# A change to a kernel

A Trainium2 kernel in raw Bass. Each change is traced through the code before it is run; then its result is given, and at the end why.

## The inputs

From the reference program:

~~~python
D_MODEL = 1024
BATCH = 1
SEQ = 2048
DEPTH = 1
CHUNK = 64
HEAD_DIM = 64
EPS = 1e-6
SWA_Q_HEADS = 8
SWA_KV_HEADS = 2
SWA_GROUP = SWA_Q_HEADS // SWA_KV_HEADS
WINDOW = 128
WINDOW_CHUNKS = WINDOW // CHUNK
SB_HEADS = 8
SB_BLOCK = 128
NUM_BUCKETS = 32
MAX_DISTANCE = 128
N_GROUPS = 4
EXPERTS_PER_GROUP = 8
N_EXPERTS = N_GROUPS * EXPERTS_PER_GROUP
TOP_K = 2
D_EXPERT = 512
ROW_BLOCK = 128
A_Q_WIDTH = SWA_Q_HEADS * HEAD_DIM
A_KV_WIDTH = SWA_KV_HEADS * HEAD_DIM
B_WIDTH = SB_HEADS * HEAD_DIM
N_BRANCH = 2
IN_WIDTHS = [A_Q_WIDTH, A_KV_WIDTH, A_KV_WIDTH, B_WIDTH, B_WIDTH, B_WIDTH, N_BRANCH * D_MODEL]
IN_WIDTH = sum(IN_WIDTHS)
IN_SPLITS = [int(v) for v in np.cumsum(IN_WIDTHS)[:-1]]
kernel_name = "hybrid_swa_stickbreak_hmoe_block"
_drawn_inputs = setup_inputs
def setup_inputs(seed: int = 0) -> dict:
    key = jax.random.key(seed)
    ks = jax.random.split(key, 20)
    f32 = jnp.float32
    nrm = lambda k, shape, scale: jax.random.normal(k, shape, f32) * scale
    return {
        "x": nrm(ks[0], (BATCH, SEQ, D_MODEL), 1.0),
        "norm_mix_g": 1.0 + nrm(ks[1], (DEPTH, D_MODEL), 0.02),
        "w_in": nrm(ks[2], (DEPTH, D_MODEL, IN_WIDTH), D_MODEL ** -0.5),
        "b_gate": nrm(ks[3], (DEPTH, N_BRANCH * D_MODEL), 0.02),
        "qa_norm_g": 1.0 + nrm(ks[4], (DEPTH, HEAD_DIM), 0.02),
        "ka_norm_g": 1.0 + nrm(ks[5], (DEPTH, HEAD_DIM), 0.02),
        "sinks": nrm(ks[6], (DEPTH, SWA_Q_HEADS), 0.5),
        "rel_bias_table": nrm(ks[7], (NUM_BUCKETS, SWA_Q_HEADS), 0.1),
        "w_proj_a": nrm(ks[8], (DEPTH, A_Q_WIDTH, D_MODEL), A_Q_WIDTH ** -0.5),
        "w_proj_b": nrm(ks[9], (DEPTH, B_WIDTH, D_MODEL), B_WIDTH ** -0.5),
        "w_out": nrm(ks[10], (DEPTH, D_MODEL, D_MODEL), D_MODEL ** -0.5),
        "norm_ffn_g": 1.0 + nrm(ks[11], (DEPTH, D_MODEL), 0.02),
        "w_group": nrm(ks[12], (DEPTH, D_MODEL, N_GROUPS), D_MODEL ** -0.5),
        "b_group": nrm(ks[13], (DEPTH, N_GROUPS), 0.01),
        "w_router": nrm(ks[14], (DEPTH, D_MODEL, N_EXPERTS), D_MODEL ** -0.5),
        "b_router": nrm(ks[15], (DEPTH, N_GROUPS, EXPERTS_PER_GROUP), 0.01),
        "w1": nrm(ks[16], (DEPTH, N_EXPERTS, D_MODEL, D_EXPERT), D_MODEL ** -0.5),
        "w3": nrm(ks[17], (DEPTH, N_EXPERTS, D_MODEL, D_EXPERT), D_MODEL ** -0.5),
        "w2": nrm(ks[18], (DEPTH, N_EXPERTS, D_EXPERT, D_MODEL), D_EXPERT ** -0.5),
    }
def setup_inputs(seed=0):
    import zlib
    import numpy as np
    out = dict(_drawn_inputs(seed))
    spreads = {}
    factors = {'b_gate': 5.142,
     'qa_norm_g': 8.0,
     'ka_norm_g': 7.195,
     'sinks': 8.0,
     'rel_bias_table': 3.117,
     'b_group': 14.067,
     'b_router': 4.218}
    for name, (base, spread) in spreads.items():
        noise = np.random.default_rng([zlib.crc32(name.encode()), seed]).standard_normal(out[name].shape)
        drawn = base * np.exp(spread * noise) if base else spread * noise
        out[name] = __import__('jax').numpy.asarray(drawn.astype(out[name].dtype))
    for name, factor in factors.items():
        out[name] = (out[name] * factor).astype(out[name].dtype)
    return out
~~~

## The kernel

This version passes the check below. Parts that the changes do not touch are left out, as marked.

~~~python
from contextlib import ExitStack
import numpy as np
import concourse.bass as bass
from concourse import mybir
F32 = mybir.dt.float32
F32R = mybir.dt.float32r
BF16 = mybir.dt.bfloat16
I32 = mybir.dt.int32
ACT = mybir.ActivationFunctionType
ALU = mybir.AluOpType
AX = mybir.AxisListType
P = 128
D = 1024
S = 2048
KD = D // P
NT = S // P
TC = 512
NC_ = S // TC
# ... lines 19 to 26 left out
NE = 32
GR = 4
EG = NE // GR
F = 512
KF = F // P
MAXB = 2 * S // P + NE
TRASH = S
OUT_ROWS = S + P
def passes3(nc, out, w_hi, w_lo, x_hi, x_lo, first, last):
    nc.tensor.matmul(out, w_hi, x_hi, start=first, stop=False)
# ... lines 37 to 39 left out
    def __init__(self, eng, sem, base=0):
        self.eng, self.sem, self.base, self.n = eng, sem, base, 0
# ... lines 42 to 45 left out
def norm_and_values(nc, x, g, ident_d, wv_d, hT_hi, hT_lo, vhl, stage, next_tiles, next_in, stored):
    with ExitStack() as c:
        sb = lambda n, s, d=F32: c.enter_context(nc.sbuf_tensor(n, s, d))
        used = []
        def sem(n):
            used.append(c.enter_context(nc.semaphore(n)))
            return used[-1]
# ... lines 53 to 108 left out
        def _(act):
            nc.scalar.preload_act_table(ACT.Sqrt)
            act.wait_ge(eps_set, 1)
            def square(n):
# ... lines 113 to 119 left out
                nc.scalar.activation(rms[:, v:v + 1], ssq[:, v:v + 1], ACT.Sqrt,
                                     scale=1.0 / D, bias=eps[:, :]).then_inc(rms_ready, 1)
# ... lines 122 to 146 left out
        def _(dve):
            def normalise(n):
# ... lines 149 to 156 left out
                nc.vector.scalar_tensor_tensor(h[:, v, :], xt[:, n % NX, :], rstd[:, v:v + 1], g_bc[:, :],
                                               ALU.mult, ALU.mult).then_inc(h_ready, 1)
            def take_lo(n):
                dve.wait_ge(hi_done, n + 1)
                t, cols = n // 4, slice(n % 4 * P, (n % 4 + 1) * P)
                nc.vector.tensor_tensor(hT_lo[t][:, :, cols], pt[:, n % 2, :, :], hT_hi[t][:, :, cols],
                                        ALU.subtract).then_inc(lo_done, 1)
            def split_wv(q):
                dve.wait_ge(wv_rounded, q + 1)
                nc.vector.tensor_tensor(wv_lo[:, 2 * q:2 * q + 2, :], wv[:, q % 2, :, :],
                                        wv_hi[:, 2 * q:2 * q + 2, :], ALU.subtract).then_inc(wv_split, 1)
            def split_v(n):
                dve.wait_ge(v_rounded, n + 1)
                nc.vector.tensor_tensor(vo[:, n % 2, :, 1, :], pv[:, n % 2, :, :], vo[:, n % 2, :, 0, :],
                                        ALU.subtract).then_inc(v_split, 1)
# ... lines 172 to 185 left out
        def _(pe):
# ... lines 187 to 194 left out
            def values(n):
# ... lines 196 to 198 left out
                t, rows = n // 4, slice(n % 4 * P, (n % 4 + 1) * P)
# ... lines 200 to 211 left out
def projection_and_banded_attention(nc, w_tiles, hT_hi, hT_lo, projF, qk_hi, qk_lo, hT_d, table, onehot, bias_z,
# ... lines 213 to 225 left out
    with ExitStack() as c:
        sb = lambda n, s, d=F32: c.enter_context(nc.sbuf_tensor(n, s, d))
        used = []
        def sem(n):
            used.append(c.enter_context(nc.semaphore(n)))
            return used[-1]
# ... lines 232 to 257 left out
        mx, negm, sneg = sb("ba_mx", [P, 8]), sb("ba_negm", [P, 8]), sb("ba_sneg", [P, 8])
# ... lines 259 to 289 left out
        def _(sp):
# ... lines 291 to 293 left out
            def store_unit(m):
                t, cols = tile_of(m), slice(m % NC_ * TC, (m % NC_ + 1) * TC)
                if m < FIRST:
                    sp.wait_ge(out_hi, m + 1)
                    sp.dma_start(projF[t, :, cols], o_hi[:, m % 2, :].bitcast(F32)).then_inc(stored[m % 2], 16)
                else:
                    sp.wait_ge(out_lo, m - FIRST + 1)
                    sp.dma_start(qk_hi[t - NF, :, cols], o_hi[:, m % 2, :].bitcast(F32)).then_inc(stored[m % 2], 16)
                    sp.dma_start(qk_lo[t - NF, :, cols], o_lo[:, m % 2, :].bitcast(F32)).then_inc(stored[m % 2], 16)
# ... lines 303 to 312 left out
            for h2 in range(2):
                half = slice(h2 * CHUNK, (h2 + 1) * CHUNK)
# ... lines 315 to 334 left out
        def _(pool):
            for half in range(2):
                pool.dma_start(tab[half * NB:(half + 1) * NB, :], table).then_inc(tab_in, 16)
# ... lines 338 to 343 left out
            pool.dma_start(bias_z.rearrange("h (i r) -> h i r", r=ZP),
                           line[:, :].unsqueeze(1).to_broadcast([8, CHUNK, ZP])).then_inc(line_stored, 16)
# ... lines 346 to 348 left out
            for h2 in range(2):
                half = slice(h2 * CHUNK, (h2 + 1) * CHUNK)
# ... lines 351 to 380 left out
        def _(act):
# ... lines 382 to 400 left out
            def rstd(n):
                act.wait_ge(ssq_done, n + 1)
                nc.scalar.activation(lnq[:, :, :], ps_q[:, :, :], ACT.Ln, scale=1.0 / HD,
                                     bias=eps[:, :]).then_inc(act_step, 1)
                nc.scalar.activation(lnk[:, :], ps_k, ACT.Ln, scale=1.0 / HD, bias=eps[:, :]).then_inc(act_step, 1)
# ... lines 406 to 408 left out
                nc.scalar.activation(rq[:, :, :], lnq[:, :, :], ACT.Exp, scale=-0.5).then_inc(act_step, 1)
                nc.scalar.activation(rk[:, :], lnk[:, :], ACT.Exp, scale=-0.5).then_inc(r_ready, 1)
# ... lines 411 to 462 left out
        def _(dve):
            chain = Chain(dve, dve_step)
            def tab_steps():
# ... lines 466 to 469 left out
                nc.vector.tensor_tensor(pair[NB:, :], tab[NB:, :], tab_hi[NB:, :], ALU.subtract).then_inc(tab_split, 1)
# ... lines 471 to 473 left out
            def split_w(t):
                dve.wait_ge(w_rounded, t + 1)
                nc.vector.tensor_tensor(wl[:, t % 2, :, :], w[:, t % 2, :, :], wh[:, t % 2, :, :],
                                        ALU.subtract).then_inc(w_split, 1)
            def take_low(m):
                if m >= FIRST:
                    dve.wait_ge(out_hi, m + 1)
                    nc.vector.tensor_tensor(o_lo[:, m % 2, :], ps[:, m % 2, :], o_hi[:, m % 2, :],
                                            ALU.subtract).then_inc(out_lo, 1)
                if m % NC_ == 1 and m >= NC_ and tile_of(m) + 1 < NTL:
                    split_w(tile_of(m) + 1)
            def norms(n):
# ... lines 486 to 489 left out
                for cc in range(2):
                    own = slice(cc * CHUNK, (cc + 1) * CHUNK)
                    nc.vector.scalar_tensor_tensor(qn[:, cc, :, :], q[:, u, :, own], gq[:, :],
                                                   rq[:, :, own], ALU.mult, ALU.mult)
                nc.vector.scalar_tensor_tensor(kn[:, :], k[:, u, :], gk[:, :], rk[:, :],
                                               ALU.mult, ALU.mult).then_inc(qk_ready, 1)
            def take_scores(n):
                dve.wait_ge(scored, n + 1)
                for g in range(2):
                    for cc in range(2):
                        b = bias_end if n == N - 1 and cc else bias
                        ins = nc.vector.scalar_tensor_tensor(
                            s[:, n % 2, cc, 2 * g:2 * g + 2, :], ps_s[:, g, cc, :, :], HD ** -0.5,
                            b[:, 2 * g:2 * g + 2, :], ALU.mult, ALU.add)
                ins.then_inc(s_ready, 1)
            def maxima(n):
                dve.wait_ge(s_ready, n + 1)
                sinks_all = sink[:, :, :].rearrange("p c t -> p (c t)")
                chain(nc.vector.tensor_reduce(mx[:, :], s[:, n % 2, :, :, :].rearrange("p c t s -> p (c t) s"),
                                              AX.X, ALU.max))
                chain(nc.vector.tensor_tensor(mx[:, :], mx[:, :], sinks_all, ALU.max))
                chain(nc.vector.tensor_scalar(negm[:, :], mx[:, :], -1.0, None, ALU.mult))
                nc.vector.tensor_tensor(sneg[:, :], negm[:, :], sinks_all, ALU.add).then_inc(max_ready, 1)
            def probs(n):
                dve.wait_ge(exp_done, n + 1)
                chain(nc.vector.tensor_tensor(den[:, :], rowsum[:, :], esink[:, :], ALU.add))
                chain(nc.vector.reciprocal(rden[:, :], den[:, :]))
                nc.vector.tensor_tensor(e[:, :, :], e[:, :, :],
                                        rden[:, :].unsqueeze(2).to_broadcast([P, 8, P]), ALU.mult) \
# ... lines 519 to 526 left out
            nc.vector.tensor_tensor(wl[:, 0, 0:KD // 2, :], w[:, 0, 0:KD // 2, :], wh[:, 0, 0:KD // 2, :],
                                    ALU.subtract).then_inc(first_split, 1)
            dve.wait_ge(w_rounded, 1)
            nc.vector.tensor_tensor(wl[:, 0, KD // 2:KD, :], w[:, 0, KD // 2:KD, :], wh[:, 0, KD // 2:KD, :],
                                    ALU.subtract).then_inc(w_split, 1)
# ... lines 532 to 563 left out
        def _(pe):
# ... lines 565 to 601 left out
            def scores(n):
# ... lines 603 to 605 left out
                for cc in range(2):
                    for pr in range(2):
                        for g in range(2):
                            rows = slice(g * HD, (g + 1) * HD)
# ... lines 610 to 659 left out
def stick_breaking_and_gates(nc, qk_hi, qk_lo, vhl, h0_hi, h0_lo, hT_d, w, w_in, wg_tiles, wg_d, b_gate, ident_d, neg_ident, mask_d,
# ... lines 661 to 665 left out
    OFF = [P * r if ch == g else 0 for _, g, ch, r in UNITS]
# ... lines 667 to 701 left out
    with ExitStack() as c:
        sb = lambda n, s, d=F32: c.enter_context(nc.sbuf_tensor(n, s, d))
        sem = lambda n: c.enter_context(nc.semaphore(n))
# ... lines 705 to 720 left out
        ps_y = c.enter_context(nc.psum_tensor("sb_psy", [P, TC], F32))
        ps_g = c.enter_context(nc.psum_tensor("sb_psg", [P, 2, TC], F32))
# ... lines 723 to 743 left out
        def _(sp):
            def load_head(h, cols=slice(0, S), parts=range(6)):
                u, t = h % 2, h // 2
                half = slice(u * HD, (u + 1) * HD)
                done = first_in if cols.stop == TC else head_in[u]
                whole = ((qs, 0, qk_hi, t), (qs, HD, qk_lo, t), (kh, 0, qk_hi, t + 4), (kh, HD, qk_hi, t + 4),
                         (kl, 0, qk_lo, t + 4), (kl, HD, qk_lo, t + 4))
                for i in parts:
                    dst, rows, src, tile = whole[i]
                    sp.dma_start(dst[rows:rows + HD, u, cols].bitcast(F32), src[tile, half, cols]).then_inc(done, 16)
# ... lines 754 to 785 left out
            load_head(0, slice(0, TC))
            sp.dma_start(bias[:, :], b_gate).then_inc(bias_in, 16)
            load_head(0, slice(TC, S))
# ... lines 789 to 830 left out
        def _(act):
            def sigmoids(j):
# ... lines 833 to 835 left out
                nc.scalar.activation(sig[:, j % 5, 0:width], z[:, j % 3, 0:width], ACT.Sigmoid, scale=HD ** -0.5)
                nc.scalar.activation(z[:, j % 3, 0:width], z[:, j % 3, 0:width], ACT.Sigmoid, scale=-HD ** -0.5) \
# ... lines 838 to 849 left out
            def take_gate(it):
# ... lines 851 to 856 left out
                nc.scalar.activation(go[:, it % 2, :], ps_g[:, it % 2, :], ACT.Sigmoid,
                                     bias=bias[:, n:n + 1]).then_inc(g_read, 1)
            def round_w(n, pc):
                part = slice(pc * KD // 2, (pc + 1) * KD // 2)
# ... lines 861 to 864 left out
                nc.scalar.copy(w_hi[:, n % 2, part, :], w[:, n % 2, part, :]).then_inc(w_rounded, 1)
            def take_y2(n):
# ... lines 867 to 869 left out
                nc.scalar.copy(y2[:, :], ps_y[HD:P, :]).then_inc(y2_done, 1)
# ... lines 871 to 890 left out
        def _(dve):
            def scan(j):
                _, g, ch, r = UNITS[j]
                width, first = TC - OFF[j], ch % 2 * TC + OFF[j]
# ... lines 895 to 902 left out
                nc.vector.tensor_tensor_scan(R[:, r, first + 1:first + width + 1], z[:, j % 3, 0:width],
                                             zeros[:, 0:width], start, ALU.mult, ALU.max).then_inc(scan_done, 1)
            def take_lo(j):
                q, r = divmod(j, 4)
                b0 = OFF[j] // P
                part = (slice(None), q % 2, slice(b0, 4), slice(r * P, (r + 1) * P))
                unit(dve, hi_done, j)
                nc.vector.tensor_tensor(aT_lo[part], ps_t[:, j % 2, b0 * P:TC].rearrange("p (b s) -> p b s", s=P),
                                        aT_hi[part], ALU.subtract).then_inc(lo_done, 1)
            def take_y(n):
# ... lines 913 to 915 left out
                nc.vector.tensor_tensor(y[:, n % 2, :], ps_y[0:HD, :], y2[:, :], ALU.add).then_inc(y_read, 1)
            def split_w(n, pc):
                part = slice(pc * KD // 2, (pc + 1) * KD // 2)
                dve.wait_ge(w_rounded, 2 * n + pc + 1)
                nc.vector.tensor_tensor(w_lo[:, n % 2, part, :], w[:, n % 2, part, :], w_hi[:, n % 2, part, :],
                                        ALU.subtract).then_inc(w_split, 1)
# ... lines 922 to 944 left out
        def _(pool):
# ... lines 946 to 952 left out
            for j in range(NU):
                _, g, ch, r = UNITS[j]
                width, first = TC - OFF[j], ch % 2 * TC + OFF[j]
                unit(pool, scan_done, j)
                nc.gpsimd.tensor_tensor(sig[:, j % 5, 0:width], sig[:, j % 5, 0:width],
                                        R[:, r, first:first + width], ALU.mult).then_inc(a_done, 1)
        @block.tensor
        def _(pe):
            def scores(j):
# ... lines 962 to 970 left out
                cols = slice(ch * TC + OFF[j], (ch + 1) * TC)
                t = 4 * g + r
                q_t = qs[:, u, P * t:P * (t + 1)]
                nc.tensor.matmul(z[:, j % 3, 0:width], q_t, kh[:, u, cols], start=True, stop=False)
                if ch == g:
                    nc.tensor.matmul(z[:, j % 3, 0:P], nident[:, :], mask[:, :], start=False, stop=False)
                nc.tensor.matmul(z[:, j % 3, 0:width], q_t, kl[:, u, cols], start=False, stop=True) \
# ... lines 978 to 985 left out
            def product(q):
# ... lines 987 to 995 left out
                for b in range(3, -1, -1):
                    cols = slice(0, (b + 1) * P if ch == g else TC)
                    for part in (aT_hi, aT_lo):
                        last = nc.tensor.matmul(ps_y[:, cols], v[:, u, 4 * ch + b, :], part[:, q % 2, b, cols],
                                                start=ch == g and b == 3 and part is aT_hi,
                                                stop=ch == NC_ - 1 and b == 0 and part is aT_lo)
                last.then_inc(quad_done, 1)
            def gate_group(m):
# ... lines 1004 to 1015 left out
                last = passes3(nc, ps_g[:, it % 2, :], w_hi[:, it % 2, k, :], w_lo[:, it % 2, k, :],
# ... lines 1017 to 1030 left out
def merge_and_output_projection(nc, yaT, ybT, gates, wp_tiles, wo_d, x, g2, wr_d, ident_d, h2_d, out, logits, cst_d, cst, b_all, b_bc,
# ... lines 1032 to 1034 left out
    NO = D // P
    NR = GR + NE
# ... lines 1037 to 1040 left out
    READ = [2 + n * 5 // 4 for n in range(NO + 1)]
    def piece(wp, wo, i):
        return wp[:, i, :, :].rearrange("p k c -> p (k c)") if i < NO else wo[:, i - NO, :]
    with ExitStack() as c:
        sb = lambda n, s, d=F32: c.enter_context(nc.sbuf_tensor(n, s, d))
        sem = lambda n: c.enter_context(nc.semaphore(n))
# ... lines 1047 to 1080 left out
        def _(sp):
# ... lines 1082 to 1128 left out
            sp.dma_start(cst[:, :], cst_d).then_inc(routing_in, 16)
# ... lines 1130 to 1137 left out
        def _(pool):
            nc.gpsimd.memset(eps[:, :], EPS).then_inc(prep, 1)
            pool.wait_ge(w_split, NW - 2)
            for n in range(NT):
                here = slice(n * P, (n + 1) * P)
# ... lines 1143 to 1155 left out
        def _(act):
# ... lines 1157 to 1175 left out
            def norm(n):
# ... lines 1177 to 1182 left out
                nc.scalar.activation(rms[:, :], ssq[:, :], ACT.Sqrt, scale=1.0 / D, bias=eps[:, :]).then_inc(rms_ready, 1)
            def take_h2T(n, hf):
# ... lines 1185 to 1187 left out
                part = slice(hf * KD // 2, (hf + 1) * KD // 2)
                nc.scalar.copy(h2T[:, part, :], ps_t[:, part, :]).then_inc(h2T_ready, 1)
# ... lines 1190 to 1217 left out
        def _(dve):
            def split_w(i):
                dve.wait_ge(w_rounded, i + 1)
                nc.vector.tensor_tensor(piece(wp_lo, wo_lo, i), rows[i % NS], piece(wp_hi, wo_hi, i),
                                        ALU.subtract).then_inc(w_split, 1)
            def split_y(ch, br):
                dve.wait_ge(y_rounded, 2 * ch + br + 1)
                src = y_first if (ch, br) == (0, 1) else y[:, :, :]
                nc.vector.tensor_tensor(y_lo[:, br, :, :], src, y_hi[:, br, :, :], ALU.subtract).then_inc(y_split, 1)
            def weigh(u):
# ... lines 1228 to 1230 left out
                nc.vector.tensor_tensor(ga[:, v, :, :], ps_m[:, u % 3, :, :], ga[:, v, :, :], ALU.mult).then_inc(weighted, 1)
                dve.wait_ge(weighted, u + 1)
                nc.vector.tensor_tensor(ga[:, v, 0, :], ga[:, v, 0, :], ga[:, v, 1, :], ALU.add).then_inc(m_ready, 1)
            def split_m(u):
                ch, n = divmod(u, NO)
                dve.wait_ge(m_rounded, u + 1)
                nc.vector.tensor_tensor(m_lo[:, ch % 2, n, :], ga[:, u % NGS, 0, :], m_hi[:, ch % 2, n, :],
                                        ALU.subtract).then_inc(m_split, 1)
            def norm(n):
                dve.wait_ge(mm_done, n + 1)
                dve.wait_ge(x_in, (n + 1) * 16)
                nc.vector.tensor_tensor(x1, ps[:, :], x1, ALU.add).then_inc(x1_done, 1)
# ... lines 1243 to 1245 left out
                nc.vector.scalar_tensor_tensor(h2, x1, rstd[:, :], g_bc[:, :], ALU.mult, ALU.mult).then_inc(h2_ready, 1)
            def take_logits(n):
# ... lines 1248 to 1250 left out
                nc.vector.tensor_tensor(logits[:, n, :], ps_l[:, 0:NR], b_bc[:, :], ALU.add).then_inc(l_read, 1)
# ... lines 1252 to 1265 left out
            for ch in range(NCH):
# ... lines 1267 to 1269 left out
                for v in range(2):
                    n = 2 * ch + v
                    norm(n)
                    if ch + 1 < NCH:
                        first = (ch + 1) * NO + 4 * v
                        for u in range(first, first + 4):
                            weigh(u)
                            if u > first:
                                split_m(u - 1)
                            if u == first + 1 and n:
                                take_logits(n - 1)
                        split_m(first + 3)
# ... lines 1282 to 1285 left out
        def _(pe):
# ... lines 1287 to 1299 left out
            def half(n, hf):
                ch, part = n // 2, slice(n % 2 * P, (n % 2 + 1) * P)
                cols = slice(hf * TC, (hf + 1) * TC)
                if hf == 0 and n:
                    pe.wait_ge(x1_done, n)
                for k in range(KD):
# ... lines 1306 to 1309 left out
                    last = passes3(nc, ps[:, cols], m_hi[:, ch % 2, k, part], m_lo[:, ch % 2, k, part],
                                   wo_hi[:, k, cols], wo_lo[:, k, cols], k == 0, k == KD - 1)
# ... lines 1312 to 1349 left out
C_IOTA, C_REV4, C_REV8, C_THR, C_TOK, C_TRI, C_ONES, C_TRASH, C_TRASH1 = 0, 128, 132, 140, 156, 172, 300, 428, 429
CW = 430
NPC = KD + KF
BT = MAXB + 3
def routing_and_experts(nc, logits, cst, h2_d, w_pieces, ident_d, out, stage):
    with ExitStack() as c:
        sb = lambda n, s, d=F32: c.enter_context(nc.sbuf_tensor(n, s, d))
        sem = lambda n: c.enter_context(nc.semaphore(n))
        HF, HK, QP = F // 2, KF // 2, KD // 2
        NR, NA, GA = GR + NE, 2 * NT, 8
        idx_all, w_all = sb("idx_all", [P, BT], I32), sb("w_all", [P, MAXB + 1])
        blk_tab, ident = sb("blk_tab", [1, 2 * NE], I32), sb("ex_ident", [P, P])
        wr = sb("ex_w", [P, NPC, D])
        wu_hi, wu_lo = sb("ex_wu_hi", [P, KD, D], F32R), sb("ex_wu_lo", [P, KD, D], F32R)
        wd_hi, wd_lo = sb("ex_wd_hi", [P, 2, KF, D], F32R), sb("ex_wd_lo", [P, 2, KF, D], F32R)
        xg, y = (stage[:, v, :, :].rearrange("p k c -> p (k c)") for v in range(2))
# ... lines 1366 to 1368 left out
        w_rows = sb("ex_w_rows", [P, 1])
        ix_x, ix_y = sb("ex_ix_x", [P, 1], I32), sb("ex_ix_y", [P, 1], I32)
        O = sb("rt_O", [P, NT, NE], BF16)
        tri, ones = sb("rt_tri", [P, P], BF16), sb("rt_ones", [P, P], BF16)
        w, vals = sb("rt_w", [P, 2, NT]), sb("rt_vals", [P, 2, NT, 3], F32R)
        tg = lambda ap, t=NT: ap.rearrange("p (t e) -> p t e", t=t)
        OH = [y[:, k * NT * NE:(k + 1) * NT * NE].rearrange("p (t g e) -> p t g e", t=NT, g=GR) for k in range(2)]
        wide, sel = s[:, :, :].rearrange("p a c -> p (a c)"), g[:, :, :].rearrange("p a c -> p (a c)")
        es, es2, key8, oh0 = (tg(sel[:, i * P:(i + 1) * P]) for i in range(4))
# ... lines 1378 to 1404 stand in the diff
        x_in, x_turned, x_rounded, x_split = (sem("ex_x_" + n) for n in ("in", "turned", "rounded", "split"))
        ix_x_ready, ix_y_ready = sem("ex_ix_x_ready"), sem("ex_ix_y_ready")
        pool_order = sem("ex_pool_order")
        s_ready, g_ready = sem("ex_s_ready"), sem("ex_g_ready")
        g_turned, g_rounded, g_split = sem("ex_g_turned"), sem("ex_g_rounded"), sem("ex_g_split")
        y_clear, y_read = sem("ex_y_clear"), sem("ex_y_read")
        added, y_free = sem("ex_added"), sem("ex_y_free")
        block = c.enter_context(nc.Block())
        iota = cst[:, C_IOTA:C_IOTA + P]
        bc = lambda ap, shape: ap.to_broadcast(shape)
        def bounds(eng, e):
            first = eng.value_load(blk_tab[0:1, bass.ds(e, 1)], min_val=0, max_val=MAXB - 1)
            end = eng.value_load(blk_tab[0:1, bass.ds(e + NE, 1)], min_val=1, max_val=MAXB)
            return first, end
        def all_experts(eng, up_weights, rows):
            def one(e, u, more=True):
                first, end = bounds(eng, e)
                with eng.Fori(first, end) as b:
                    rows(b, first, e, u, more)
                if more:
                    up_weights(e + 1, end)
            with eng.Fori(0, NE // 2 - 1) as i:
                for u in range(2):
                    one(i * 2 + u, u)
            one(NE - 2, 0)
            one(NE - 1, 1, more=False)
        def total(eng):
            return eng.value_load(blk_tab[0:1, 2 * NE - 1:2 * NE], min_val=NE, max_val=MAXB)
        @block.sync
        def _(sp):
# ... lines 1435 to 1438 left out
                sp.dma_start(wr[:, j, :], w_pieces[bass.ds(e * NPC + j, 1), :, :]
                             .rearrange("a p c -> p (a c)")).then_inc(w_in[j], 16)
            def up(e):
                for j in range(KD):
                    sp.wait_ge(up_split, e * KD + (j + 1))
                    load(e + 1, j)
            for j in range(KD):
                sp.wait_ge(up_split, j + 1)
                sp.dma_start(wr[:, j, :], w_pieces[NPC + j, :, :]).then_inc(w_in[j], 16)
# ... lines 1448 to 1454 stand in the diff
                for k in range(KF):
                    load(e + 2, KD + k)
                up(e + 1)
        @block.gpsimd
        def _(pool):
            nc.gpsimd.sem_inc(y_free, 1)
            def fetch(b):
                nc.gpsimd.tensor_copy(ix_x[:, :], idx_all[:, bass.ds(b + 1, 1)]).then_inc(ix_x_ready, 1)
                pool.wait_ge(ix_x_ready, b + 1)
                nc.gpsimd.sem_inc(pool_order, 1)
                nc.gpsimd.indirect_dma_start(xg[:, :], None, h2_d,
                                             bass.IndirectOffsetOnAxis(ap=ix_x[:, 0:1], axis=0)) \
                    .then_inc(x_in, 16)
            def add(b):
                nc.gpsimd.tensor_copy(ix_y[:, :], idx_all[:, bass.ds(b, 1)]).then_inc(ix_y_ready, 1)
                nc.gpsimd.tensor_copy(w_rows[:, :], w_all[:, bass.ds(b, 1)]).then_inc(ix_y_ready, 1)
                pool.wait_ge(ix_y_ready, b * 2 + 2)
                pool.wait_ge(y_read, b + 1)
# ... lines 1473 to 1479 stand in the diff
            fetch(1)
            n = total(pool)
            with pool.Fori(0, n) as b:
                add(b)
                pool.wait_ge(x_turned, b + 2)
                fetch(b + 2)
                pool.wait_ge(added, b * 16 + 16)
                nc.gpsimd.sem_inc(y_free, 1)
            add(n)
            pool.wait_ge(added, n * 16 + 16)
            pool.wait_ge(x_in, n * 16 + 32)
        @block.scalar
        def _(act):
# ... lines 1493 to 1498 stand in the diff
            def first_down(k):
                act.wait_ge(w_in[KD + k], 16)
                nc.scalar.copy(wd_hi[:, 0, k, :], wr[:, KD + k, :]).then_inc(down_rounded, 1)
            act.wait_ge(exp_in, 1)
            nc.scalar.activation(gs, gs, ACT.Exp).then_inc(exp_out, 1)
            first_up(0)
            first_up(1)
            act.wait_ge(exp_in, 2)
            nc.scalar.activation(ed, ed, ACT.Exp).then_inc(exp_out, 1)
            nc.scalar.preload_act_table(ACT.Silu)
            for j in range(2, KD):
                first_up(j)
# ... lines 1511 to 1515 left out
            def up_weights(e, first):
                for j in range(KD):
                    act.wait_ge(w_in[j], e * 16 + 16)
                    act.wait_ge(up_used, first * KD + (j + 1))
                    nc.scalar.copy(wu_hi[:, j, :], wr[:, j, :]).then_inc(up_rounded, 1)
            def down_weights(e, u, b=None, lo=0, hi=KF):
                for k in range(lo, hi):
# ... lines 1523 to 1525 left out
                    nc.scalar.copy(wd_hi[:, u, k, :], wr[:, KD + k, :]).then_inc(down_rounded, 1)
            def rows(b, first, e, u, more):
# ... lines 1528 to 1530 left out
                def round_g(h):
                    act.wait_ge(g_turned, b * 2 + (h + 1))
                    nc.scalar.copy(g_hi[:, h * HK:(h + 1) * HK, :].rearrange("p k r -> p (k r)"),
                                   ps_g[:, h, 0:HF]).then_inc(g_rounded, 1)
# ... lines 1535 to 1540 left out
                    down_weights(e + 1, 1 - u, b, 2, 3)
                silu(1)
                round_x(b + 1)
                round_g(1)
                if more:
                    down_weights(e + 1, 1 - u, b, 3, 4)
            def take_y(b):
                act.wait_ge(block_done, b + 1)
                act.wait_ge(ix_y_ready, b * 2 + 2)
                act.wait_ge(y_free, b + 1)
# ... lines 1551 to 1562 stand in the diff
            E = logits[:, :, GR:NR].rearrange("p t (g e) -> p t g e", g=GR)
            by_group = wide.rearrange("p (t g e) -> p t g e", t=NT, g=GR)
            by_expert = wide.rearrange("p (t e) -> p t e", t=NT)
            def first_max(out1h, src, m, key, kmax, rev, width):
                ch(V.tensor_reduce(m, src, AX.X, ALU.max))
                ch(V.tensor_tensor(key, src, bc(m.unsqueeze(2), [P, NT, width]), ALU.is_equal))
                ch(V.tensor_tensor(key, key, bc(rev.unsqueeze(1), [P, NT, width]), ALU.mult))
                ch(V.tensor_reduce(kmax, key, AX.X, ALU.max))
                ch(V.tensor_tensor(out1h, key, bc(kmax.unsqueeze(2), [P, NT, width]), ALU.is_equal))
            first_max(ohg, G, gm, key4, gk, cst[:, C_REV4:C_REV4 + GR], GR)
            V.tensor_tensor(gs, G, bc(gm.unsqueeze(2), [P, NT, GR]), ALU.subtract).then_inc(exp_in, 1)
            ch(V.tensor_tensor(by_group, E, bc(ohg.unsqueeze(3), [P, NT, GR, EG]), ALU.mult))
            ch(V.tensor_reduce(es, by_group.rearrange("p t g e -> p t e g"), AX.X, ALU.add))
            rev8 = cst[:, C_REV8:C_REV8 + EG]
            first_max(oh[0], es, mx0, key8, gk, rev8, EG)
            ch(V.scalar_tensor_tensor(es2, oh[0], -3.0e38, es, ALU.mult, ALU.add))
            first_max(oh[1], es2, mx1, key8, gk, rev8, EG)
            V.tensor_tensor(ed, mx1, mx0, ALU.subtract).then_inc(exp_in, 1)
            for k in range(2):
                ch(V.tensor_tensor(OH[k], bc(ohg.unsqueeze(3), [P, NT, GR, EG]),
                                   bc(oh[k].unsqueeze(2), [P, NT, GR, EG]), ALU.mult))
            flat = [OH[k].rearrange("p t g e -> p t (g e)") for k in range(2)]
            V.tensor_tensor(O[:, :, :], flat[0], flat[1], ALU.add).then_inc(O_ready, 1)
            trash, trash1 = cst[:, C_TRASH:C_TRASH + 1], cst[:, C_TRASH1:C_TRASH1 + 1]
            dve.wait_ge(exp_out, 2)
            ch(V.tensor_reduce(gsum, gs, AX.X, ALU.add))
            ch(V.reciprocal(gtop, gsum))
# ... lines 1590 to 1602 stand in the diff
                ch(V.tensor_tensor(by_expert, dest, flat[k], ALU.mult))
                ch(V.tensor_reduce(d[:, k * NT:(k + 1) * NT], by_expert, AX.X, ALU.add))
            ch(V.tensor_copy(di, d))
# ... lines 1606 to 1642 stand in the diff
            def up_weights(e, first):
                for j in range(KD):
                    dve.wait_ge(up_rounded, e * KD + (j + 1))
                    nc.vector.tensor_tensor(wu_lo[:, j, :], wr[:, j, :], wu_hi[:, j, :],
                                            ALU.subtract).then_inc(up_split, 1)
            def down_piece(n, u, k):
                dve.wait_ge(down_rounded, n * KF + (k + 1))
                nc.vector.tensor_tensor(wd_lo[:, u, k, :], wr[:, KD + k, :], wd_hi[:, u, k, :],
                                        ALU.subtract).then_inc(down_split, 1)
            def first_up(j):
                dve.wait_ge(up_rounded, j + 1)
                nc.vector.tensor_tensor(wu_lo[:, j, :], wr[:, j, :], wu_hi[:, j, :], ALU.subtract).then_inc(up_split, 1)
            def rows(b, first, e, u, more):
                def gate(h):
                    dve.wait_ge(s_ready, b * 2 + (h + 1))
                    nc.vector.tensor_tensor(g[:, h, :], ps_h[:, h, 1, :], s[:, h, :], ALU.mult).then_inc(g_ready, 1)
                def split_g(h):
                    dve.wait_ge(g_rounded, b * 2 + (h + 1))
                    part = slice(h * HK, (h + 1) * HK)
                    nc.vector.tensor_tensor(g_lo[:, part, :].rearrange("p k r -> p (k r)"), ps_g[:, h, 0:HF],
                                            g_hi[:, part, :].rearrange("p k r -> p (k r)"),
                                            ALU.subtract).then_inc(g_split, 1)
                gate(0)
                if more:
                    down_piece(b + 1, 1 - u, 0)
                    down_piece(b + 1, 1 - u, 1)
                split_g(0)
                if more:
                    down_piece(b + 1, 1 - u, 2)
                gate(1)
                split_x(b + 1)
                split_g(1)
# ... lines 1675 to 1687 stand in the diff
            nc.tensor.sem_inc(up_used, KD)
            nc.tensor.sem_inc(block_done, 1)
            pe.wait_ge(sums_ready, 1)
            pe.wait_ge(O_ready, 1)
            for t in range(NT):
                last = nc.tensor.matmul(ps_c[:, 0:NE], ones[:, :], O[:, t, :], start=t == 0, stop=t == NT - 1)
            last.then_inc(counted, 1)
            nc.tensor.matmul(ps_r, tri[:, :], O[:, :, :], start=True, stop=False)
            for t in range(NT - 1):
                last = nc.tensor.matmul(ps_r[:, t + 1:, :], ones[:, :],
                                        O[:, t, :].unsqueeze(1).to_broadcast([P, NT - 1 - t, NE]),
# ... lines 1699 to 1708 stand in the diff
            pe.wait_ge(ident_in, 16)
            def turn_x(b):
                pe.wait_ge(x_in, b * 16 + 16)
                for k in range(KD):
                    last = nc.tensor.transpose(ps_x[:, k, :], xg[:, k * P:(k + 1) * P], ident[:, :])
                last.then_inc(x_turned, 1)
            def rows(b, first, e, u, more):
                def up(h, lo, hi):
                    for q in range(lo, hi):
                        j = h * QP + q
                        pe.wait_ge(up_split, e * KD + (j + 1))
                        for k in (2 * q, 2 * q + 1):
                            cols = slice((k % 2) * F, (k % 2 + 1) * F)
                            last = passes3(nc, ps_h[:, h, :, :].rearrange("p a c -> p (a c)"), x_hi[:, k, :],
                                           x_lo[:, k, :], wu_hi[:, j, cols], wu_lo[:, j, cols], k == 0, k == KD - 1)
                        last.then_inc(up_used, 1)
                def turn_g(h):
                    pe.wait_ge(g_ready, b * 2 + (h + 1))
                    for k in range(HK):
                        last = nc.tensor.transpose(ps_g[:, h, k * P:(k + 1) * P], g[:, h, k * P:(k + 1) * P], ident[:, :])
                    last.then_inc(g_turned, 1)
                def down(k):
                    pe.wait_ge(down_split, first * KF + (k + 1))
                    for m in range(2):
                        cols = slice(m * TC, (m + 1) * TC)
                        last = passes3(nc, ps_y[:, cols], g_hi[:, k, :], g_lo[:, k, :], wd_hi[:, u, k, cols],
                                       wd_lo[:, u, k, cols], k == 0, k == KF - 1)
# ... lines 1736 to 1739 left out
                up(1, 0, QP // 2)
                turn_g(0)
                up(1, QP // 2, QP)
                turn_x(b + 1)
                turn_g(1)
                pe.wait_ge(g_split, b * 2 + 1)
                pe.wait_ge(y_read, b + 1)
                down(0)
                down(1)
# ... lines 1749 to 1756 stand in the diff
    with ExitStack() as c:
        dram = lambda n, s: nc.dram_tensor(n, s, F32, kind="Internal").ap()
        projF = dram("projF", [NF, P, SPAD])
        qk_hi, qk_lo = dram("qk_hi", [NQK, P, S]), dram("qk_lo", [NQK, P, S])
        gates = dram("gates", [NG, P, S])
        wg_d = dram("wg_d", [2, NG, P, KD, P])
        hT_d, vhl = dram("hT_d", [2, NC_, P, KD, TC]), dram("vhl", [HB, P, NT, P])
        bias_z = dram("band_bias", [8, CHUNK * (CHUNK + P)])
        yaT, ybT = dram("yaT", [4, P, S]), dram("ybT", [4, P, S])
        h2 = dram("h2", [OUT_ROWS, D])
        stage = c.enter_context(nc.sbuf_tensor("w_stage", [P, 2, KD, P], F32))
# ... lines 1768 to 1771 left out
        with ExitStack() as c0:
            chunk = lambda n, where: where.enter_context(nc.sbuf_tensor(n, [P, KD, TC], F32R))
            h0_hi, h0_lo = chunk("h0_hi", c0), chunk("h0_lo", c0)
            with ExitStack() as c1:
# ... lines 1776 to 1778 left out
                ip_sems = projection_and_banded_attention(nc, w_in, hT_hi, hT_lo, projF, qk_hi, qk_lo, hT_d, table, onehot,
# ... lines 1780 to 1783 left out
        sb = lambda n, s, d: c.enter_context(nc.sbuf_tensor(n, s, d))
        logits, cst, b_bc = sb("logits", [P, NT, GR + NE], F32), sb("rt_cst", [P, CW], F32), sb("rt_bias", [P, GR + NE], F32)
        merge_and_output_projection(nc, yaT, ybT, gates, wp, wo, x, g2, wr, ident, h2, out, logits, cst_d, cst, b_all, b_bc,
                                    stage, mo_w_in, yb_stored, gates_stored)
        routing_and_experts(nc, logits, cst, h2, w_exp, ident, out, stage)
def constants():
    f = np.float32
    p = np.arange(P)
    cst = np.zeros((P, CW), f)
    cst[:, C_IOTA:C_IOTA + P] = p
    cst[:, C_REV4:C_REV4 + GR] = np.arange(GR, 0, -1)
    cst[:, C_REV8:C_REV8 + EG] = np.arange(EG, 0, -1)
    cst[:, C_THR:C_THR + NT] = P * np.arange(NT)
    cst[:, C_THR] = -1
    cst[:, C_TOK:C_TOK + NT] = p[:, None] + P * np.arange(NT) + 1
    cst[:, C_TRI:C_TRI + P] = p[:, None] < p[None, :]
    cst[:, C_ONES:C_ONES + P] = 1
    cst[:, C_TRASH] = TRASH + p
    cst[:, C_TRASH1] = TRASH + p + 1
# ... lines 1803 to 1807 left out
    return {
# ... lines 1809 to 1813 left out
        "cst_d": cst,
    }
def kernel(**inputs):
# ... lines 1817 to 1829 left out
    w13 = np.stack([a["w1"][0], a["w3"][0]], axis=2).reshape(NE, KD // 2, 2, P, 2, 2, F // 2) \
        .transpose(0, 5, 1, 3, 2, 4, 6).reshape(NE, KD, P, 2 * F)
    w_exp = np.concatenate([w13, a["w2"][0].reshape(NE, KF, P, D)], axis=1).reshape(NE * (KD + KF), P, D)
    arrays = {
# ... lines 1834 to 1842 left out
        "table": a["rel_bias_table"],
# ... lines 1844 to 1859 left out
~~~

## The check

Each version is built for the chip and then run in the instruction-level simulator with its race detector on. The run must end, and the outputs must be finite and agree with the reference within bounds. A version can fail by a data race, a semaphore race, a deadlock, NaN or inf, wrong values, a read of memory that it has not written, or a refusal by the build. The simulator fills memory that was never written with NaN and refuses most reads of bytes that still belong to an earlier tile.

## Change 1, to the kernel above

~~~diff
--- before.py
+++ after.py
@@ -1378,27 +1378,29 @@
         d, hi, lo = (sel[:, i * NA:(i + 1) * NA] for i in range(3))
         di, hi_i, lo_i = (sel[:, i * NA:(i + 1) * NA].bitcast(I32) for i in range(3, 6))
         nblk, ends, off = (sel[:, i * NE:(i + 1) * NE] for i in range(6, 9))
-        blk1h = xg[:, 0:GA * 64].rearrange("p (a b) -> p a b", a=GA)
-        small = xg[:, GA * 64:]
+        blk1h = y[:, 0:GA * 64].rearrange("p (a b) -> p a b", a=GA)
+        small = xg[:, 0:512]
         oh = [oh0, tg(small[:, 0:P])]
         key4, ohg, gs = (tg(small[:, P + i * 64:P + (i + 1) * 64]) for i in range(3))
         gm, gk, gsum, gtop, mx0, mx1, ed, sd = (small[:, 320 + i * NT:320 + (i + 1) * NT] for i in range(8))
-        mx, tmp = [mx0, mx1], small[:, 448:512]
+        mx, tmp = [mx0, mx1], wide[:, 0:64]
+        first = sb("rt_first", [P, NA, 2], F32R)
         dest = logits[:, :, 0:NE]
-        row1h = wd_hi[:, 1, 0:2, :].rearrange("p k c -> p (k c)").rearrange("p (v a r) -> p v a r", v=2, a=GA)
+        row1h = wd_hi[:, 1, :, :].rearrange("p k c -> p (k c)").rearrange("p (a r) -> p a r", a=NA)
         rows1h = wd_lo[:, 1, 0:3, :].rearrange("p k c -> p (k c)").rearrange("p (v a c b) -> p v a c b", v=2, a=GA, c=3)
         ps_h = c.enter_context(nc.psum_tensor("ex_ps_h", [P, 2, 2, HF], F32))
         ps_x = c.enter_context(nc.psum_tensor("ex_ps_x", [P, KD, P], F32))
         ps_g = c.enter_context(nc.psum_tensor("ex_ps_g", [P, 2, TC], F32))
         ps_y = c.enter_context(nc.psum_tensor("ex_ps_y", [P, D], F32))
         ps_r, ps_c = ps_h[:, 0, :, :].rearrange("p a c -> p (a c)").rearrange("p (t e) -> p t e", t=NT), ps_h[:, 1, 0, :]
-        ps_b = ps_g[:, 0, :]
+        ps_b, ps_f = ps_g[:, 0, :], ps_g[:, 1, 0:2]
         w_in = [sem(f"ex_w_in{j}") for j in range(NPC)]
         step, ident_in = sem("rt_step"), sem("rt_ident_in")
         exp_in, exp_out, sums_ready = sem("rt_exp_in"), sem("rt_exp_out"), sem("rt_sums_ready")
         O_ready, counted, ranked = sem("rt_O_ready"), sem("rt_counted"), sem("rt_ranked")
         hot_ready, hot_used = sem("rt_hot_ready"), sem("rt_hot_used")
-        idx_ready, tab_ready = sem("rt_idx_ready"), sem("rt_tab_ready")
+        first_hot, first_used, first_ready = sem("rt_first_hot"), sem("rt_first_used"), sem("rt_first_ready")
+        blk_ready, tab_ready = sem("rt_blk_ready"), sem("rt_tab_ready")
         up_rounded, up_split, up_used = sem("ex_up_rounded"), sem("ex_up_split"), sem("ex_up_used")
         down_rounded, down_split = sem("ex_down_rounded"), sem("ex_down_split")
         block_done = sem("ex_block_done")
@@ -1448,7 +1450,7 @@
             for k in range(KF):
                 sp.wait_ge(down_split, k + 1)
                 sp.dma_start(wr[:, KD + k, :], w_pieces[NPC + KD + k, :, :]).then_inc(w_in[KD + k], 16)
-            sp.wait_ge(tab_ready, 1)
+            sp.wait_ge(blk_ready, 1)
             with sp.Fori(0, NE - 2) as e:
                 end = sp.value_load(blk_tab[0:1, bass.ds(e + NE, 1)], min_val=1, max_val=MAXB)
                 sp.wait_ge(down_split, end * KF + KF)
@@ -1473,7 +1475,7 @@
                 nc.gpsimd.sem_inc(pool_order, 1)
                 nc.gpsimd.indirect_dma_start(out, bass.IndirectOffsetOnAxis(ap=ix_y[:, 0:1], axis=0),
                                              y[:, :], None, compute_op=ALU.add).then_inc(added, 16)
-            pool.wait_ge(idx_ready, 1)
+            pool.wait_ge(first_ready, 1)
             fetch(0)
             pool.wait_ge(tab_ready, 1)
             pool.wait_ge(x_turned, 1)
@@ -1493,6 +1495,8 @@
             nc.scalar.preload_act_table(ACT.Exp)
             nc.scalar.copy(tri[:, :], cst[:, C_TRI:C_TRI + P])
             nc.scalar.copy(ones[:, :], cst[:, C_ONES:C_ONES + P]).then_inc(sums_ready, 1)
+            nc.scalar.activation(ps_y[:, :].rearrange("p (a b) -> p a b", a=KD), bc(iota.unsqueeze(1), [P, KD, P]),
+                                 ACT.Copy, scale=0.0).then_inc(y_clear, 1)
             def first_up(j):
                 act.wait_ge(w_in[j], 16)
                 nc.scalar.copy(wu_hi[:, j, :], wr[:, j, :]).then_inc(up_rounded, 1)
@@ -1551,12 +1555,11 @@
                 nc.scalar.activation(y[:, :], ps_y[:, :], ACT.Copy, scale=w_rows[:, :]).then_inc(y_read, 1)
             round_x(0)
             act.wait_ge(y_clear, 1)
-            act.wait_ge(tab_ready, 1)
+            act.wait_ge(blk_ready, 1)
             all_experts(act, up_weights, rows)
             take_y(total(act))
         @block.vector
         def _(dve):
-            nc.vector.memset(ps_y[:, :], 0.0).then_inc(y_clear, 1)
             V = nc.vector
             ch = Chain(dve, step)
             G = logits[:, :, 0:GR]
@@ -1590,13 +1593,20 @@
             ch(V.tensor_scalar(sd, ed, 1.0, None, ALU.add))
             ch(V.reciprocal(sd, sd))
             dve.wait_ge(counted, 1)
-            blocks = wide.rearrange("p (e t) -> p e t", e=NE)
-            ch(V.tensor_tensor(blocks, bc(ps_c[:, 0:NE].unsqueeze(2), [P, NE, NT]),
-                               bc(cst[:, C_THR:C_THR + NT].unsqueeze(1), [P, NE, NT]), ALU.is_gt))
-            ch(V.tensor_reduce(nblk, blocks, AX.X, ALU.add))
+            ch(V.tensor_scalar(nblk, ps_c[:, 0:NE], float(P - 1), None, ALU.add))
+            ch(V.tensor_copy(di, nblk))
+            ch(V.tensor_single_scalar(di, di, 7, ALU.logical_shift_right))
+            ch(V.tensor_copy(nblk, di))
+            ch(V.tensor_scalar(nblk, nblk, 1.0, None, ALU.max))
             ch(V.tensor_tensor_scan(ends, cst[:, C_ONES:C_ONES + NE], nblk, 0.0, ALU.mult, ALU.add))
             ch(V.tensor_tensor(off, ends, nblk, ALU.subtract))
+            V.tensor_copy(blk_tab[:, 0:NE], off[0:1, :])
+            V.tensor_copy(blk_tab[:, NE:2 * NE], ends[0:1, :])
             ch(V.tensor_scalar(off, off, float(P), None, ALU.mult))
+            ch(V.tensor_tensor(w[:, 0, :], gtop, sd, ALU.mult))
+            for k in range(2):
+                V.tensor_copy(vals[:, k, :, 0], cst[:, C_TOK:C_TOK + NT])
+            ch(V.tensor_tensor(w[:, 1, :], w[:, 0, :], ed, ALU.mult))
             dve.wait_ge(ranked, 1)
             ch(V.tensor_tensor(dest, ps_r, bc(off.unsqueeze(1), [P, NT, NE]), ALU.add))
             for k in range(2):
@@ -1606,37 +1616,41 @@
             V.tensor_single_scalar(hi_i, di, 7, ALU.logical_shift_right)
             ch(V.tensor_single_scalar(lo_i, di, P - 1, ALU.bitwise_and))
             V.tensor_copy(hi, hi_i)
-            V.tensor_copy(lo, lo_i)
-            ch(V.tensor_tensor(w[:, 0, :], gtop, sd, ALU.mult))
-            ch(V.tensor_tensor(w[:, 1, :], w[:, 0, :], ed, ALU.mult))
-            for k in range(2):
-                V.tensor_copy(vals[:, k, :, 0], cst[:, C_TOK:C_TOK + NT])
+            ch(V.tensor_copy(lo, lo_i))
+            V.scalar_tensor_tensor(first[:, :, :], bc(hi.unsqueeze(2), [P, NA, 2]), 0.0,
+                                   bc(vals[:, :, :, :].rearrange("p k t c -> p (k t) c")[:, :, 0:1], [P, NA, 2]),
+                                   ALU.is_equal, ALU.mult)
+            for m in range(NA // GA):
+                part = slice(m * GA, (m + 1) * GA)
+                V.tensor_tensor(row1h[:, part, :], bc(iota.unsqueeze(1), [P, GA, P]),
+                                bc(lo[:, part].unsqueeze(2), [P, GA, P]), ALU.is_equal).then_inc(first_hot, 1)
+            for cols in (slice(0, 1), slice(MAXB + 1, BT)):
+                V.tensor_scalar(idx_all[:, cols], iota[:, cols], 0.0, trash, ALU.mult, ALU.add)
+            V.memset(w_all[:, 0:1], 0.0).then_inc(blk_ready, 1)
             ch(V.tensor_copy(vals[:, :, :, 1], w[:, :, :]))
             ch(V.tensor_tensor(vals[:, :, :, 2], w[:, :, :], vals[:, :, :, 1], ALU.subtract))
+            dve.wait_ge(first_used, 1)
+            ch(V.tensor_scalar(tmp[:, 0:1], ps_f[:, 0:1], 0.0, trash1, ALU.is_equal, ALU.mult))
+            V.scalar_tensor_tensor(idx_all[:, 1:2], ps_f[:, 0:1], -1.0, tmp[:, 0:1], ALU.add, ALU.add) \
+                .then_inc(first_ready, 1)
             val = vals[:, :, :, :].rearrange("p k t c -> p (k t) c")
             for m in range(NA // GA):
                 v, part = m % 2, slice(m * GA, (m + 1) * GA)
-                if m >= 2:
-                    dve.wait_ge(hot_used, m - 1)
-                V.tensor_tensor(row1h[:, v, :, :], bc(iota.unsqueeze(1), [P, GA, P]),
-                                bc(lo[:, part].unsqueeze(2), [P, GA, P]), ALU.is_equal)
                 if m:
                     dve.wait_ge(hot_ready, m)
                 ch(V.tensor_tensor(blk1h, bc(iota[:, 0:64].unsqueeze(1), [P, GA, 64]),
                                    bc(hi[:, part].unsqueeze(2), [P, GA, 64]), ALU.is_equal))
+                if m >= 2:
+                    dve.wait_ge(hot_used, m - 1)
                 V.tensor_tensor(rows1h[:, v, :, :, :], bc(blk1h.unsqueeze(2), [P, GA, 3, 64]),
                                 bc(val[:, part, :].unsqueeze(3), [P, GA, 3, 64]), ALU.mult).then_inc(hot_ready, 1)
-            V.tensor_tensor(blk_tab[:, 0:NE], ends[0:1, :], nblk[0:1, :], ALU.subtract)
-            ch(V.tensor_copy(blk_tab[:, NE:2 * NE], ends[0:1, :]))
-            for cols in (slice(0, 1), slice(MAXB + 1, BT)):
-                V.tensor_scalar(idx_all[:, cols], iota[:, cols], 0.0, trash, ALU.mult, ALU.add)
-            ch(V.memset(w_all[:, 0:1], 0.0))
-            dve.wait_ge(hot_used, NA // GA)
-            ch(V.tensor_scalar(tmp, ps_b[:, 0:64], 0.0, trash1, ALU.is_equal, ALU.mult))
-            V.scalar_tensor_tensor(idx_all[:, 1:MAXB + 1], ps_b[:, 0:64], -1.0, tmp, ALU.add, ALU.add) \
-                .then_inc(idx_ready, 1)
-            ch(V.tensor_copy(w_all[:, 1:MAXB + 1], ps_b[:, 64:128]))
-            V.tensor_tensor(w_all[:, 1:MAXB + 1], w_all[:, 1:MAXB + 1], ps_b[:, 128:192], ALU.add).then_inc(tab_ready, 1)
+            def table():
+                dve.wait_ge(hot_used, NA // GA)
+                ch(V.tensor_scalar(tmp[:, 1:], ps_b[:, 1:64], 0.0, trash1, ALU.is_equal, ALU.mult))
+                V.scalar_tensor_tensor(idx_all[:, 2:MAXB + 1], ps_b[:, 1:64], -1.0, tmp[:, 1:], ALU.add, ALU.add)
+                ch(V.tensor_copy(w_all[:, 1:MAXB + 1], ps_b[:, 64:128]))
+                V.tensor_tensor(w_all[:, 1:MAXB + 1], w_all[:, 1:MAXB + 1], ps_b[:, 128:192], ALU.add) \
+                    .then_inc(tab_ready, 1)
             def split_x(b):
                 dve.wait_ge(x_rounded, b + 1)
                 nc.vector.tensor_tensor(x_lo[:, :, :], ps_x[:, :, :], x_hi[:, :, :], ALU.subtract).then_inc(x_split, 1)
@@ -1675,13 +1689,13 @@
                 if more:
                     down_piece(b + 1, 1 - u, 3)
             first_up(0)
-            first_up(1)
             split_x(0)
-            for j in range(2, KD):
+            table()
+            for j in range(1, KD):
                 first_up(j)
             for k in range(KF):
                 down_piece(0, 0, k)
-            dve.wait_ge(tab_ready, 1)
+            dve.wait_ge(blk_ready, 1)
             all_experts(dve, up_weights, rows)
         @block.tensor
         def _(pe):
@@ -1699,10 +1713,15 @@
                                         start=False, stop=t == NT - 2)
             last.then_inc(ranked, 1)
             for m in range(NA // GA):
+                pe.wait_ge(first_hot, m + 1)
+                for a in range(m * GA, (m + 1) * GA):
+                    last = nc.tensor.matmul(ps_f, row1h[:, a, :], first[:, a, :], start=a == 0, stop=a == NA - 1)
+            last.then_inc(first_used, 1)
+            def table(m):
                 pe.wait_ge(hot_ready, m + 1)
                 for i in range(GA):
                     a = m * GA + i
-                    last = nc.tensor.matmul(ps_b[:, 0:192], row1h[:, m % 2, i, :],
+                    last = nc.tensor.matmul(ps_b[:, 0:192], row1h[:, a, :],
                                             rows1h[:, m % 2, i, :, :].rearrange("p c b -> p (c b)"),
                                             start=a == 0, stop=a == NA - 1)
                 last.then_inc(hot_used, 1)
@@ -1749,8 +1768,11 @@
                 pe.wait_ge(g_split, b * 2 + 2)
                 down(2)
                 down(3)
+            for m in range(NA // GA - 1):
+                table(m)
             turn_x(0)
-            pe.wait_ge(tab_ready, 1)
+            table(NA // GA - 1)
+            pe.wait_ge(blk_ready, 1)
             all_experts(pe, lambda e, first: None, rows)
 def build(nc, x, g1, w_in, w_vb, w_gate, b_gate, g_q, g_k, sinks, table, wp, wo, g2, wr, b_all, w_exp,
           ident, pair_ones, neg_ident, mask, onehot, cst_d, out):
~~~

### Trace

1. The hunks, in order.
- Declarations: `blk1h` moves from `xg` to `y[:, 0:512]`; `small` becomes `xg[:, 0:512]`; `tmp` moves to `wide[:, 0:64]`. `first` (256 bytes a partition) is new, `row1h` grows to all of `wd_hi[:, 1]`, and `ps_f` is two columns of `ps_g` bank 1. New semaphores are `first_hot`, `first_used`, `first_ready` and `blk_ready`; `idx_ready` goes.
- SP, Act, DVE and PE wait on `blk_ready` where they waited on `tab_ready`.
- Pool's `fetch(0)` waits on `first_ready`.
- Act, not DVE, clears `ps_y`.
- DVE: `nblk` by shift, `blk_tab` early, a fast path for block 0, and the rest in `table()` after `split_x(0)`.
- PE: the `first` matmuls, then `table(0..2)`, `turn_x(0)`, `table(3)`.

2. Shapes. `MAXB` = 2·2048/128+32 = 64, `BT` = 67, `NA` = 32, `GA` = 8. `row1h` needs 32·128 = 4096 = KF·D. `rows1h` keeps 2·8·3·64 = 3072. `blk1h` is 8·64 = 512. `small` fills 128 + 3·64 + 8·16 = 448 of 512. All fit.

3. Is the new `nblk` the old value? The old thresholds were -1, 128, 256 and so on, so a count of 0 gave 1 and 129 gave 2. Now (c+127)>>7, then max 1: 0 gives 1, 128 gives 1, 129 gives 2. `di` is `sel[:, 96:128]`, clear of `nblk` at 192, `ends` at 224 and `off` at 256; `es`, which covered it, is dead. The values are equal.

4. `V.tensor_copy(blk_tab[:, 0:NE], off[0:1, :])` is followed, with no wait between, by an in-place multiply of `off`. Could the copy see multiplied values? It is read-then-write on one engine; the Trainium skill says VectorE is strict FIFO and the next op does not start until the pipe empties. Its warning concerns reads after writes. Act's `sigmoids` has the same shape: it reads `z`, then overwrites `z`. The copy's own input is chained. Closed.

5. Read-after-write in the added DVE code. `vals[...,0]` copies are unchained, but the following `ch(w[:, 1, :])` and many chained steps separate them from `first`. `hi` is copied before `ch(V.tensor_copy(lo, lo_i))`. `first` itself has no increment; the next instruction, `row1h` with `first_hot`, does, and PE waits on it. DVE is FIFO, the form `norms` uses for `qn` under `qk_ready`. `tmp[:, 0:1]` is chained before its reader.

6. Fast-path value. `first` is (hi==0)·token; the matmul with `row1h` puts the token at row `lo`. An empty row gives 0, so `tmp` = TRASH+p+1 and index TRASH+p; a filled one gives token-1. Column 1 is written here, columns 2 to 64 in `table()`, and 0, 65, 66 by the constants. All 67 are covered, and `ps_b[:, 1:64]` matches `tmp[:, 1:]` and `idx_all[:, 2:65]` at 63. The moving operand has two F32R columns, within one bank.

7. Buffers under `xg`. `fetch(0)` may overwrite `small` after `first_ready`. Readers of `sd`, `ed`, `gtop`, `oh[1]` and `ohg` all precede it in the DVE stream; Act's exponentials are covered by `exp_out` 2. `tmp` and `blk1h`, needed later, left `xg`. Under `y`, `OH[0]` is last read in the chained `by_expert` product, so `blk1h` may overwrite it. Act writes `y` in `take_y(0)` only after `ix_y_ready` 2, which Pool gives after `tab_ready`; by then `hot_used` 4 was seen.

8. Hot loop. m=0 and 1 write slots 0 and 1. m=2 waits `hot_ready` 2, rebuilds `blk1h`, waits `hot_used` 1, rewrites slot 0; m=3 waits `hot_used` 2. PE `table(m)` waits `hot_ready` m+1. `row1h` is now whole, so no slot of it is reused.

9. Does the cycle through `turn_x(0)` close? PE runs `table(0..2)`, then needs `x_in` 16, from `fetch(0)` after `first_ready`; DVE gave that before the hot loop. DVE m=3 needs only `hot_used` 2. DVE then takes `first_up(0)` (Act's copy is early) and `split_x(0)`, which needs Act's `round_x(0)` after `x_turned` 1. DVE `table()` needs `hot_used` 4, from `table(3)`, which follows `turn_x(0)` and needs `hot_ready` 4. `tab_ready` then frees Pool for `fetch(1)`. SP's weight loads wait `up_split` counts, which DVE continues after `table()`. No cycle.

10. Early release by `blk_ready`. Its increment follows both `blk_tab` writes on FIFO DVE. Act now enters `rows(0)` before the table ends. Can `silu(0)` overwrite `tmp` in `s`? It needs PE's up products of half 0, whose pieces 1 to 3 wait for `up_split` from `first_up(1..3)`, behind `table()` on DVE. Can `down_weights(1, 1, ...)` overwrite `row1h` in `wd_hi[:, 1]` before PE finishes `table(3)`? The head of Act's `rows` is among the left-out lines. DVE puts `gate(0)` ahead of its `down_piece` calls, and any placement after `silu(0)` or `take_y(0)` is ordered: PE's up products come after `table(3)`, and the skill says matmuls complete in program order. The printed lines give no earlier write. `wd_lo[:, 1]` is written by DVE after its own wait on `hot_used` 4.

11. PSUM. While DVE reads `ps_f` (bank 1 of `ps_g`), PE runs `table(0)` in bank 0. When DVE reads `ps_c` in the second bank of `ps_h`, PE writes `ps_r` in the first. DVE reads `ps_b` while PE may write `ps_h`; `turn_g(0)` into `ps_b`'s bank waits for `g_ready`, behind `table()`. The `first_mm` clear covers one bank, so `ps_f` and `ps_b` groups do not disturb each other, nor does `turn_x` in `ps_x`.

12. The Act clear. `cst` is already read by the two copies before it; the output is 8·128 = 1024 fp32 over `ps_y`, finite input times 0.0. Its reader `take_y(0)` is on Act after `y_clear` 1; PE's `down` waits `y_read`. Legal and ordered. The 256 added bytes cannot be weighed, as the total is not printed.

13. No fault stands. The riskiest access is Act's early write into `wd_hi[:, 1]` against PE's `table(3)`; the closing link is `silu(0)` depending on PE products issued after it, with two left-out stretches in Act's `rows`. The forecast is a pass.

Verdict before the run: it passes the check (chance of passing: 80 in 100).

### Result

The version failed with a data race.

~~~text
RaceCondition: Single-core race (core 0)
WRITE(ex_g) without proper synchronization with prior op READ(ex_g) which is DVE instruction #1460, but this WRITE is only synchronized with DVE instructions through #1459.
Prior Instruction I-21020 : DVE TensorCopy wait:S[rt_step]>=31 out=[dt.int32@blk_tab_set:[[64, 1], [1, 32]]] in=[dt.float32@ex_g_set+256:[[512, 1], [1, 32]]] 
Current Instruction I-21022 : DVE TensorScalarPtr out=[dt.float32@ex_g_set+256:[[512, 128], [1, 32]]] in=[dt.float32@ex_g_set+256:[[512, 128], [1, 32]], 128] op0=AluOpType.mult reverse0=False op1=AluOpType.bypass reverse1=False apply_transpose=False is_tensor_scalar_addr=False is_scalar_tensor_tensor=False is_tensor_tensor_scan=False negate_second_output=False  update:S[rt_step]++1
~~~

## Trying a fix

The prior instruction, I-21020, is DVE #1460: `V.tensor_copy(blk_tab[:, 0:NE], off[0:1, :])`. It waits for `rt_step` >= 31, the count of the chained subtraction that made `off`, and reads 32 elements at `ex_g` offset 256, which is `off`. The current instruction, I-21022, is `ch(V.tensor_scalar(off, off, float(P), None, ALU.mult))`, writing the same elements. `ch` adds the wait behind its instruction, so the multiply has only the subtraction's wait in front and is ordered through #1459. The copy carries no increment. The change moved that copy from `off` in front of the multiply; step 4 saw the pair but took queue order for completion. A repair can put a counted wait between them. Chaining the first copy does so directly, and keeps the early block table.

~~~diff
--- before.py
+++ after.py
@@ -1601,5 +1601,5 @@
             ch(V.tensor_tensor_scan(ends, cst[:, C_ONES:C_ONES + NE], nblk, 0.0, ALU.mult, ALU.add))
             ch(V.tensor_tensor(off, ends, nblk, ALU.subtract))
-            V.tensor_copy(blk_tab[:, 0:NE], off[0:1, :])
+            ch(V.tensor_copy(blk_tab[:, 0:NE], off[0:1, :]))
             V.tensor_copy(blk_tab[:, NE:2 * NE], ends[0:1, :])
             ch(V.tensor_scalar(off, off, float(P), None, ALU.mult))
~~~

The copy now raises `rt_step` to 32 and DVE waits for it before the multiply, so the read of `off` is complete. No space is added, and the later counts come from the chain itself. The other rewrites, `blk1h`, `rows1h`, `tmp` and `xg`, have a wait behind their readers. The main remaining risk is a hidden race of Act's early `down_weights` against `row1h` in `wd_hi[:, 1]`, which rests on left-out lines and looks ordered by `silu(0)`. Chance of passing: 82 in 100.

The patched version passed the check.

The run confirms that the wait behind the `off` copy ends the reported race; the version was not run on a chip. The patch cures the fault and gives up only the freedom of the `ends` copy and the multiply to start before the `off` copy completes. The change did not move the `off` copy: the old line was a subtraction, `ends[0:1, :], nblk[0:1, :], ALU.subtract`. The guess about Act's `down_weights` rested on left-out lines; the pass reports no race there.

## Why change 1 failed

The rule is the checker's, shown by the message: program order on DVE alone did not order this write after the earlier read. Before the change, `blk_tab` was built from `ends` and `nblk` after `off` was scaled. Chip harm is unclear: the Trainium skill calls VectorE strict FIFO with a flush between ops, but lets an instruction that is not held start earlier, and its measured hazard is read-after-write.

The trace in hindsight. Step 4 found the exact pair and closed it wrongly: "the Trainium skill says VectorE is strict FIFO and the next op does not start until the pipe empties." The same skill warns that a next op which is not held starts earlier. The parallel with `sigmoids` was no proof: that pair runs on Act, over one PSUM slice that is read and written with the same pattern, while here DVE reads one partition of an SBUF buffer and then writes 128. "The copy's own input is chained" protects the read from an earlier write, not the read from a later one.

The printed code gave a hint: in the hot loop DVE waits on its own `hot_ready` before it overwrites `blk1h`, which an earlier DVE instruction read.

Step 5 leaned on a chained neighbour for unchained copies, which is sound only where a later increment on DVE is waited on before the reader, as it is there. Step 11 named an overlap that cannot occur, without harm: `table(0)` waits for `hot_ready` 1, which DVE gives after its reads of `ps_f`. Because step 4 was closed, step 13 found no fault and forecast a pass with the fault in hand.

To carry over. When a change puts an unchained VectorE read ahead of a VectorE write to the same bytes, check that a semaphore increment carried by the read, or by a later compute instruction of that engine, is waited on before the write, or that an explicit drain stands between them; FIFO order alone did not satisfy the race detector for this pair.
